# A change to a kernel

A Trainium2 kernel in Tile. Each change is traced through the code before it is run; then its result is given, and at the end why.

## The inputs

From the reference program:

~~~python
D_MODEL = 1024
BATCH = 1
SEQ = 256
DEPTH = 1
MEM_LEN = 256
D_CONV = D_MODEL
CONV_KERNEL = 31
D_SHORT = D_MODEL
SHORT_KERNEL = 3
D_POOL = D_MODEL
POOL_WINDOWS = (2, 4, 8, 16)
N_POOL_GROUPS = 4
POOL_GROUP = D_POOL // N_POOL_GROUPS
N_BRANCHES = 3
D_IN_PROJ = 2 * D_CONV + 3 * D_SHORT + D_POOL + N_BRANCHES * D_MODEL
N_XHEADS = 4
XHEAD_DIM = D_MODEL // N_XHEADS
N_EXPERTS = 32
TOP_K = 4
D_EXPERT = D_MODEL
SWIGLU_LIMIT = 7.0
SWIGLU_ALPHA = 1.702
EXPERT_BLOCK = 128
DEEPNORM_ALPHA = float((2 * DEPTH) ** 0.25)
DEEPNORM_BETA = float((8 * DEPTH) ** -0.25)
LN_EPS = 1e-5
kernel_name = "hybrid_conv_pool_xattn_moe_deepnorm"
~~~

The reference program's inputs, by name, type and shape:

~~~text
x: float32 [1, 256, 1024]
mem: float32 [1, 256, 1024]
mem_ln_g: float32 [1024]
mem_ln_b: float32 [1024]
w_in: float32 [1, 1024, 9216]
b_in: float32 [1, 9216]
conv_a_w: float32 [1, 31, 1024]
conv_a_b: float32 [1, 1024]
ln_a_g: float32 [1, 1024]
ln_a_b: float32 [1, 1024]
w_a_out: float32 [1, 1024, 1024]
b_a_out: float32 [1, 1024]
conv_b_w: float32 [1, 3, 1024]
w_b_out: float32 [1, 1024, 1024]
pool_w: float32 [1, 4, 256, 256]
pool_scale: float32 [1, 1024]
w_mix_out: float32 [1, 1024, 1024]
ln1_g: float32 [1, 1024]
ln1_b: float32 [1, 1024]
w_xq: float32 [1, 1024, 1024]
w_xk: float32 [1, 1024, 1024]
w_xv: float32 [1, 1024, 1024]
w_xo: float32 [1, 1024, 1024]
ln2_g: float32 [1, 1024]
ln2_b: float32 [1, 1024]
router_w: float32 [1, 1024, 32]
router_b: float32 [1, 32]
w_gu: float32 [1, 32, 1024, 2048]
b_gu: float32 [1, 32, 2048]
w_down: float32 [1, 32, 1024, 1024]
b_down: float32 [1, 32, 1024]
ln3_g: float32 [1, 1024]
ln3_b: float32 [1, 1024]
~~~

## The kernel

This version passes the check below. Parts that the changes do not touch are left out, as marked.

~~~python
from contextlib import ExitStack
from collections import deque
import numpy as np
import concourse.bass as bass
import concourse.tile as tile
from concourse import mybir
from concourse.bass import ds
from concourse._compat import with_exitstack
FP = mybir.dt.float32
FR = mybir.dt.float32r
BF = mybir.dt.bfloat16
I32 = mybir.dt.int32
AF = mybir.ActivationFunctionType
OP = mybir.AluOpType
AX = mybir.AxisListType.X
PSUM = bass.MemoryType.PSUM
D = 1024
T = 256
NE = 32
TAPS = 31
CAP = 64
# ... lines 22 to 26 left out
PC = {}
_n = 0
for _name, _w in (("b_in", 72), ("conv_a", 8 * TAPS), ("conv_a_b", 8), ("ln_a_g", 8), ("ln_a_b", 8),
                  ("b_a_out", 8), ("conv_b", 24), ("pool_scale", 8), ("inv", 64), ("mem_g", 8), ("mem_b", 8),
                  ("ln2_g", 8), ("ln2_b", 8), ("router", 256), ("router_b", 32), ("b_gu", 512)):
    PC[_name] = _n
    _n += _w
NPAR = _n
NPAR1 = PC["router"]
NATIVE_IN = (48, 49, 50, 51, 52, 53, 54, 55)
def dense_order():
# ... lines 38 to 46 left out
    for i in range(8):
        o += [("b_out", i), ("in", 56 + i), ("in", 64 + i)]
    o += [("in", 48 + i) for i in range(8)]
    o += [("xk", i) for i in range(8)]
    o += [("a_out", i) for i in range(8)]
    o += [("mix", (kp, h)) for h in range(2) for kp in range(4)]
    o += [("xv", (kp, 1)) for kp in range(4)]
    o += [("xq", i) for i in range(8)]
    o += [("xo", (0, 0)), ("xo", (0, 1)), ("xo", (1, 0)), ("xo", (1, 1)),
          ("xo", (2, 0)), ("xo", (3, 0)), ("xo", (2, 1)), ("xo", (3, 1))]
    return o
# ... lines 58 to 65 stand in the diff
        self._e, self._c, self._k = engine, clock, key
    def __getattr__(self, name):
        f = getattr(self._e, name)
        def call(*args, **kw):
            o = kw.get("out", args[0] if args else None)
            n = 1
            for x in o.shape[1:]:
                n *= x
            if self._k == "pe":
                rate = n / 2400.0
                if name == "transpose":
                    t = rate * 2
                else:
                    t = rate if args[1].dtype == FR else 4 * rate
            else:
                src = kw.get("in_", args[1] if len(args) > 1 else None)
                if name in ("bn_stats", "tensor_reduce"):
                    n = 1
                    for x in src.shape[1:]:
# ... lines 85 to 91 left out
def trunk(ctx, tc, xT, xn, mem, wd, wm, bdn, par, rows, out, upto=None):
    nc = tc.nc
    clock = {"pe": 6.0, "dve": 4.0, "step": 0, "hold": 0}
    ACT, POOL, SP = nc.scalar, nc.gpsimd, nc.sync
    PE, DVE = Paced(nc.tensor, clock, "pe"), Paced(nc.vector, clock, "dve")
    ctx.enter_context(tc.manual_schedule())
    perm = ctx.enter_context(tc.tile_pool(name="perm", bufs=1))
    ringA = ctx.enter_context(tc.tile_pool(name="ringA", bufs=1))
    dense = ExitStack()
    early = ExitStack()
    ep = early.enter_context(tc.tile_pool(name="early", bufs=1, side="right"))
    bp = dense.enter_context(tc.tile_pool(name="big", bufs=1))
    big = {k: None for k in range(9)}
    dp = dense.enter_context(tc.tile_pool(name="dense", bufs=1))
    pp = dense.enter_context(tc.tile_pool(name="dpsum", bufs=1, space=PSUM))
    def slot(k, shape, dt, name):
        return bp.tile(shape, dt, name=name, tag=f"b{k}")
    raw, whi, wlo = {}, {}, {}
    LOOK = 2
    def load(u):
# ... lines 112 to 124 stand in the diff
    load(0)
    SP.dma_start(out=x_raw[:, pieces[1]], in_=xT[:, pieces[1]])
    SP.dma_start(out=x_raw[:, pieces[2]], in_=xT[:, pieces[2]])
    load(1)
    pt = perm.tile([128, NPAR], FP, name="par")
    SP.dma_start(out=pt[:, :NPAR1], in_=par[:, :NPAR1])
    load(2)
    memn = ep.tile([128, 2, D], FP, name="memn", tag="e1")
    SP.dma_start(out=memn, in_=mem.rearrange("(c p) d -> p c d", p=128))
    def pc(name, j, n=1):
        return pt[:, PC[name] + j:PC[name] + j + n]
    jp = dp.tile([128, 128], I32, name="jp", tag="z5")
    POOL.iota(jp, pattern=[[1, 128]], base=0, channel_multiplier=-1)
    ident = perm.tile([128, 128], FP, name="ident")
    DVE.tensor_scalar(ident, jp, 0.0, None, op0=OP.is_equal)
    ones = perm.tile([128, 128], FP, name="ones")
    DVE.memset(ones, 1.0 / D)
    eps = perm.tile([128, 1], FP, name="eps")
    DVE.memset(eps, EPS)
    onesb = perm.tile([128, 128], BF, name="onesb")
    DVE.memset(onesb, 1.0)
    below = perm.tile([128, 128], BF, name="below")
    DVE.tensor_scalar(below, jp, 0.0, None, op0=OP.is_gt)
    slots = perm.tile([128, CAP], FP, name="slots")
    POOL.iota(slots, pattern=[[1, CAP]], base=1, channel_multiplier=0, allow_small_or_imprecise_dtypes=True)
    def split(hi, lo, src):
        ACT.activation(hi, src, AF.Copy)
        DVE.tensor_tensor(lo, src, hi, op=OP.subtract)
# ... lines 153 to 164 left out
    def tmp(name, dt=FP, w=T):
        return dp.tile([128, w], dt, name=name, tag="t1", bufs=6)
    def pd(name="pd"):
        return pp.tile([128, 512], FP, name=name, tag="pd", bufs=5)
    def ptile(name="pt"):
        return pp.tile([128, 512], FP, name=name, tag="pt", bufs=3)
# ... lines 171 to 184 left out
    def mm_tok(u, acc, hi, lo, rw, kp, first, last):
        for c in range(2):
            for k in range(2):
                kk = 2 * kp + k
# ... lines 189 to 210 left out
    def at(key, fn):
        later.setdefault(key, []).append(fn)
    def ln_rows(pool, j, **kw):
        r = pool.tile([128, 2, D], FP, name=f"rows{j}", **kw)
        for a in range(2):
            POOL.dma_start(out=r[:, a, :], in_=rows[2 * j + a:2 * j + a + 1, :].to_broadcast([128, D]))
        return r
    def ln_tiles(n):
        st = perm.tile([128, 2, 2, 6], FP, name=f"st{n}", tag="ln_st")
        mv = perm.tile([128, 2, 2], FP, name=f"mv{n}", tag="ln_mv")
        rs = perm.tile([128, 3, 2], FP, name=f"rs{n}", tag="ln_rs")
        return st, mv, rs
    def ln_part(t, c, h, st):
        DVE.bn_stats(out=st[:, c, h, :], in_=t[:, c, h * 512:(h + 1) * 512])
# ... lines 225 to 233 left out
    def ln_apply(o, t, c, mv, rs, g, b):
        DVE.scalar_tensor_tensor(t[:, c, :], t[:, c, :], mv[:, c, 0:1], g, op0=OP.subtract, op1=OP.mult)
        DVE.scalar_tensor_tensor(o[:, c, :], t[:, c, :], rs[:, 1, c:c + 1], b, op0=OP.mult, op1=OP.add)
    def ln_unit(o, t, c, mv, rs, act):
        if act:
            ACT.activation(o[:, c, :], t[:, c, :], AF.Identity, scale=rs[:, 1, c:c + 1], bias=rs[:, 2, c:c + 1])
        else:
            DVE.tensor_scalar(o[:, c, :], t[:, c, :], mv[:, c, 0:1], rs[:, 1, c:c + 1],
                              op0=OP.subtract, op1=OP.mult)
    def transposed(src, evac):
        for j in range(4):
            p = ptile("tr").rearrange("p (d t) -> p d t", d=2)
            for c in range(2):
                for d in range(2):
                    k = 2 * j + d
                    PE.transpose(p[:, d, c * 128:(c + 1) * 128], src[:, c, k * 128:(k + 1) * 128], ident)
            evac(j, p)
    def mem_norm():
        st, mv, rs = ln_tiles(0)
# ... lines 253 to 258 left out
    def mem_transpose():
        def ev(j, p):
            for d in range(2):
                k = 2 * j + d
                ACT.activation(memT[:, k, :], p[:, d, :], AF.Identity, scale=pc("mem_g", k), bias=pc("mem_b", k))
        transposed(memn, ev)
    upad = [ep.tile([128, TAPS - 1 + T], FP, name=f"u{i}") for i in range(8)]
    for i in range(8):
        POOL.memset(upad[i][:, :TAPS - 1], 0.0)
    def conv_tap(i, k):
        a, w = aconv[:, i, :], pc("conv_a", i * TAPS + k)
        if k == 0:
            DVE.tensor_scalar(a, upad[i][:, 0:T], w, pc("conv_a_b", i), op0=OP.mult, op1=OP.add)
        else:
            DVE.scalar_tensor_tensor(a, upad[i][:, k:k + T], w, a, op0=OP.mult, op1=OP.add)
    def conv_pair(i):
        for k in range(TAPS):
            bgadd(lambda k=k: (conv_tap(i, k), conv_tap(i + 1, k)))
    an_hi = an_lo = None
    csum = {}
    def conv_sum(i):
        if i == 0:
            csum["s"] = perm.tile([128, T], FP, name="csum", tag="lgT")
            DVE.tensor_tensor(csum["s"], aconv[:, 0], aconv[:, 1], op=OP.add)
        else:
            for j in range(2):
# ... lines 285 to 293 stand in the diff
            PE.matmul(box["p"], ones, src(), start=True, stop=True)
        def center():
            for h in range(2):
                s = slice(4 * h, 4 * h + 4)
                DVE.tensor_tensor(aconv[:, s], aconv[:, s], box["p"][:, None, :].to_broadcast([128, 4, T]),
                                  op=OP.subtract)
                ACT.activation(sq[:, s], aconv[:, s], AF.Square)
        def tree():
            DVE.tensor_tensor(sq[:, 0:2], sq[:, 0:2], sq[:, 2:4], op=OP.add)
            DVE.tensor_tensor(sq[:, 4:6], sq[:, 4:6], sq[:, 6:8], op=OP.add)
            DVE.tensor_tensor(sq[:, 0:2], sq[:, 0:2], sq[:, 4:6], op=OP.add)
            DVE.tensor_tensor(sq[:, 0], sq[:, 0], sq[:, 1], op=OP.add)
        def fin():
            std = tmp("std")
            ACT.activation(std, box["p"], AF.Sqrt, bias=eps)
            DVE.reciprocal(std, std)
            box["r"] = std
        def quarter(h):
            s = slice(2 * h, 2 * h + 2)
            DVE.tensor_tensor(aconv[:, s], aconv[:, s], box["r"][:, None, :].to_broadcast([128, 2, T]), op=OP.mult)
            for i in range(2 * h, 2 * h + 2):
                ACT.activation(sq[:, i, :], aconv[:, i, :], AF.Sigmoid, bias=pc("ln_a_b", i), scale=pc("ln_a_g", i))
                DVE.tensor_scalar(aconv[:, i, :], aconv[:, i, :], pc("ln_a_g", i), pc("ln_a_b", i),
                                  op0=OP.mult, op1=OP.add)
        def finish(h):
            s = slice(2 * h, 2 * h + 2)
# ... lines 320 to 336 left out
    def pool_in(c, p):
# ... lines 338 to 343 left out
        src, k, n = cur, 1, 0
        while k < win:
            dst = wpad[1 + n % 2]
            DVE.tensor_tensor(dst[:, :, PADW:], src[:, :, PADW:], src[:, :, PADW - k:PADW - k + T], op=OP.add)
            src, k, n = dst, 2 * k, n + 1
# ... lines 349 to 373 left out
        ACT.activation(t, p, AF.Identity, bias=pc("b_in", 24 + i))
# ... lines 375 to 388 left out
    state = {}
    def ev_q(i, p):
        h, j = divmod(i, 2)
        if j == 0:
            state["q", h] = dp.tile([128, 2, T], FP, name="q", tag=f"z{h % 2}")
        ACT.activation(state["q", h][:, j, :], p, AF.Copy, scale=1.0 / 16.0)
    def scores(h):
        q = state["q", h]
        sp = ptile("sc").rearrange("p (c m) -> p c m", c=2)
        for c in range(2):
            for kd in range(2):
                PE.matmul(sp[:, c, :], q[:, kd, c * 128:(c + 1) * 128], K[:, 2 * h + kd, :],
                          start=(kd == 0), stop=(kd == 1))
        mx = dp.tile([128, 4], FP, name="mx", tag="mx", bufs=2)
        DVE.tensor_reduce(out=mx[:, 0:2], in_=sp, axis=AX, op=OP.max, negate=True)
        pr = dp.tile([128, 2, T], FP, name="pr", tag=f"z{2 + h % 2}")
        for c in range(2):
            ACT.activation(pr[:, c, :], sp[:, c, :], AF.Exp, bias=mx[:, c:c + 1], accum_out=mx[:, 2 + c:3 + c])
        DVE.reciprocal(mx[:, 2:4], mx[:, 2:4])
        for c in range(2):
            DVE.tensor_scalar(pr[:, c, :], pr[:, c, :], mx[:, 2 + c:3 + c], None, op0=OP.mult)
        state["pr", h] = pr
    def prob_t(h):
        p = ptile("prT").rearrange("p (m t) -> p m t", m=2)
        for mc in range(2):
            for c in range(2):
                PE.transpose(p[:, mc, c * 128:(c + 1) * 128], state["pr", h][:, c, mc * 128:(mc + 1) * 128], ident)
        t = dp.tile([128, 2, T], FP, name="prTs", tag=f"z{4 + h % 2}")
        ACT.activation(t, p, AF.Copy)
        state["prT", h] = t
    def pv(h):
        t = state["prT", h]
        p = ptile("pv").rearrange("p (d t) -> p d t", d=2)
        for d in range(2):
            c0 = h * 256 + d * 128
# ... lines 424 to 436 stand in the diff
    def evac(u, kind, arg, p):
        if kind == "in":
            if arg < 8:
                state["pa"] = p
            elif arg < 16:
                i = arg - 8
                sg = sigm(p, arg, tmp("sg"))
                DVE.scalar_tensor_tensor(upad[i][:, TAPS - 1:], state["pa"], pc("b_in", i), sg,
                                         op0=OP.add, op1=OP.mult)
                if i % 2 == 1:
                    conv_pair(i - 1)
# ... lines 448 to 458 left out
            elif arg < 56:
                sigm(p, arg, state["sa"][:, arg - 48, :])
            elif arg < 64:
                sg = sigm(p, arg, tmp("sb"))
# ... lines 463 to 473 left out
        elif kind == "a_out":
            t = tmp("ya")
            DVE.scalar_tensor_tensor(t, p, pc("b_a_out", arg), state["sa"][:, arg, :], op0=OP.add, op1=OP.mult)
            DVE.tensor_tensor(m[:, arg, :], m[:, arg, :], t, op=OP.add)
            split_late(state["m_hi"][:, arg, :], state["m_lo"][:, arg, :], m[:, arg, :])
        elif kind == "xq":
            ev_q(arg, p)
    operand = {"in": lambda: (x_hi, x_lo, x_raw), "xk": lambda: (None, None, memT),
               "b_out": lambda: (bu_hi, bu_lo, None), "a_out": lambda: (an_hi, an_lo, None),
               "xq": lambda: (state["x1_hi"], state["x1_lo"], None)}
    def step(u):
# ... lines 485 to 490 left out
        run_pend()
        if kind in operand:
            p = mm_ch(u, *operand[kind]())
            clock["dve"] = max(clock["dve"], clock["pe"])
            evac(u, kind, arg, p)
        elif kind == "pool":
            mm_pool(u, arg)
        else:
            kp, h = arg
            if kp == 0:
                state["acc", h] = [pd("acc") for _ in range(2)]
# ... lines 502 to 508 stand in the diff
                        ACT.activation(state["V"][:, c, h * 512:(h + 1) * 512], acc[c], AF.Copy)
            else:
                hi, lo = (state["m_hi"], state["m_lo"]) if kind == "mix" else (state["o_hi"], state["o_lo"])
                mm_tok(u, acc, hi, lo, None, kp, kp == 0, kp == 3)
                if kp == 3:
                    if h == 0:
                        state["ln"] = ln_tiles(1 if kind == "mix" else 2)
                    for c in range(2):
                        residual(state["x1"], acc, h, c)
                        ln_part(state["x1"], c, h, state["ln"][0])
        clock["dve"] = max(clock["dve"], clock["pe"] - 3.0)
        for f in later.pop(("post", u), []):
            f()
        run_bg(clock["pe"] + SLACK)
    first = {ka: u for u, ka in enumerate(ORDER)}
    at(("post", first["in", 9]), mem_norm)
    at(("post", first["in", 12]), mem_transpose)
    for h in range(4):
        u = first["xq", 2 * h + 1]
        at(("post", u + 1), lambda h=h: scores(h))
        at(("post", u + 3), lambda h=h: prob_t(h))
        at(("post", u + 4), lambda h=h: pv(h))
    def ln1_tail():
        x1, (st, mv, rs), r = state["x1"], state["ln"], state["rows1"]
        ln_scale(None, st, mv, rs, False)
# ... lines 534 to 544 stand in the diff
        if i == 0:
            split_raw(0)
    split_raw(1)
# ... lines 548 to 613 stand in the diff
        return mq.tile([128, 512], FP, name=name, tag="mi", bufs=2)
    lq = misc("lg")
    for c in range(2):
        PE.transpose(lq[:, c * NE:(c + 1) * NE], lgT[:, c * 128:(c + 1) * 128], ident[:NE, :NE])
    sh = [128, 2, NE]
# ... lines 619 to 657 stand in the diff
    PE.matmul(pq[:, NE:2 * NE], below, selb[:, 1, :], start=False, stop=True)
# ... lines 659 to 682 stand in the diff
                k = 2 * j + d
                n = 0
                for part in (yh, yl):
                    for c in range(2):
# ... lines 687 to 712 stand in the diff
            PE.transpose(hT[:, q].rearrange("p a b -> p (a b)"), hs[:, q * 128:(q + 1) * 128], ident)
        hb = mw.tile([128, 4, 2, CAP], FP, name="hb", tag="hb", bufs=2)
        DVE.tensor_tensor(hb, hT, bias.rearrange("p (q h) -> p q h", h=2)[:, :, :, None]
                          .to_broadcast([128, 4, 2, CAP]), op=OP.add)
        sg = mw.tile([128, 4, CAP], FP, name="sg", tag="sg", bufs=2)
        DVE.tensor_scalar(hb[:, :, 0, :], hb[:, :, 0, :], LIMIT, None, op0=OP.min)
        ACT.activation(sg, hb[:, :, 0, :], AF.Sigmoid, scale=SWISH)
# ... lines 720 to 732 stand in the diff
        return hs
    def evac_y(ys, yp, po):
        ACT.activation(ys[po:po + 64, 0:512], yp[0:64, :], AF.Copy)
        DVE.tensor_copy(out=ys[po:po + 64, 512:1024], in_=yp[64:128, :])
    def hpt():
        return mq.tile([128, 512], FP, name="hp", tag="hp", bufs=2)
# ... lines 739 to 745 stand in the diff
                p = misc("sc")
                PE.matmul(p, GTp[:rows_, c, :], ys[:rows_, h * 512:(h + 1) * 512], start=True, stop=True)
# ... lines 748 to 766 stand in the diff
                p = misc("bd")
                PE.matmul(p, gT[:, c * 128:(c + 1) * 128], bd[:, h * 512:(h + 1) * 512], start=True, stop=True)
                o = acc[:, c, h * 512:(h + 1) * 512]
                DVE.scalar_tensor_tensor(o, o, ALPHA, p, op0=OP.mult, op1=OP.add)
# ... lines 771 to 777 stand in the diff
                ce = nc.values_load(cnt[0:1, ds(e, 1)], **kw)
                for j in range(1, T // CAP):
                    with tc.If(ce > CAP * j):
                        over_block(e, j, wv, bg)
    def over_block(e, j, wv, bg):
        col = mw.tile([128, 20], FP, name="col", tag="col")
        DVE.tensor_scalar(col[:, 0:2], posm[:, :, ds(e, 1)].rearrange("p c e -> p (c e)"), float(-CAP * j), None,
                          op0=OP.add)
        DVE.tensor_copy(out=col[:, 2:4], in_=gates[:, :, ds(e, 1)].rearrange("p c e -> p (c e)"))
        DVE.tensor_copy(out=col[:, 4:20], in_=bg[:, ds(e, 1), :].rearrange("p e n -> p (e n)"))
        G = mw.tile([128, 2, CAP], FR, name="G", tag="G", bufs=2)
        Gg = mw.tile([128, 2, CAP], FP, name="Gg", tag="Gg")
        s3 = [128, 2, CAP]
        DVE.tensor_tensor(G, col[:, 0:2][:, :, None].to_broadcast(s3), slots[:, None, :].to_broadcast(s3),
                          op=OP.is_equal)
        DVE.tensor_tensor(Gg, G, col[:, 2:4][:, :, None].to_broadcast(s3), op=OP.mult)
        xg = mw.tile([128, 8, CAP], FP, name="xgo", tag="act", bufs=2)
        p = misc("xgo").rearrange("p (d t) -> p d t", d=8)
        for k in range(8):
            n = 0
            for part in (yh, yl):
                for c in range(2):
                    PE.matmul(p[:, k, :], part[:, c, k * 128:(k + 1) * 128], G[:, c], start=(n == 0), stop=(n == 3))
                    n += 1
        for k in range(8):
            ACT.activation(xg[:, k, :], p[:, k, :], AF.Identity, scale=pc("ln2_g", k), bias=pc("ln2_b", k))
        p = misc("gto")
        for c in range(2):
            PE.transpose(p[:CAP, c * 128:(c + 1) * 128], Gg[:, c, :], ident)
        GT = mw.tile([CAP, 2, 128], FP, name="GTo", tag="GTo")
        ACT.activation(GT, p[:CAP, :T].rearrange("p (c t) -> p c t", c=2), AF.Copy)
        act = mw.tile([128, 8, CAP], FP, name="act", tag="act", bufs=2)
        def piece(u, k):
            w = new_ys("wo")
            SP.dma_start(out=w, in_=wv[ds(e, 1), u, :, k * 1024:(k + 1) * 1024].rearrange("e p c -> (e p) c"))
# ... lines 813 to 826 stand in the diff
    todo = []
# ... lines 828 to 882 stand in the diff
def row_units(w):
    return {(kp, h): np.ascontiguousarray(
        w[kp * 256:(kp + 1) * 256, h * 512:(h + 1) * 512].reshape(2, 128, 512).transpose(1, 0, 2)).reshape(128, 1024)
        for kp in range(4) for h in range(2)}
def pack(i):
    f = {k: np.asarray(v) for k, v in i.items()}
    x, mem = f["x"][0], f["mem"][0]
    src = {"in": col_units(f["w_in"][0]), "xk": col_units(f["w_xk"][0]), "xq": col_units(f["w_xq"][0]),
           "b_out": col_units(f["w_b_out"][0]), "a_out": col_units(f["w_a_out"][0]),
           "mix": row_units(f["w_mix_out"][0]), "xv": row_units(f["w_xv"][0]), "xo": row_units(f["w_xo"][0])}
    pw = f["pool_w"][0]
    pu = []
    for h in range(2):
        t = [pw[(4 * h + j) // 2].reshape(2, 128, 2, 128)[:, :, j % 2, :].transpose(1, 0, 2) for j in range(4)]
        pu.append(np.stack(t, axis=1).reshape(128, 1024))
# ... lines 898 to 907 stand in the diff
        return w.reshape(taps, 8, 128).transpose(2, 1, 0).reshape(128, 8 * taps)
    inv = np.zeros((4, 16), np.float32)
    for g, w in enumerate(WINS):
        inv[g] = 1.0 / np.minimum(np.arange(16) + 1, w)
    par = np.concatenate([
        col(f["b_in"][0], 72), chw(f["conv_a_w"][0], TAPS), col(f["conv_a_b"][0], 8), col(f["ln_a_g"][0], 8),
        col(f["ln_a_b"][0], 8), col(f["b_a_out"][0], 8), chw(f["conv_b_w"][0], 3), col(f["pool_scale"][0], 8),
        np.broadcast_to(inv.reshape(1, 64), (128, 64)), col(f["mem_ln_g"], 8), col(f["mem_ln_b"], 8),
        col(f["ln2_g"][0], 8), col(f["ln2_b"][0], 8),
        f["router_w"][0].reshape(8, 128, NE).transpose(1, 0, 2).reshape(128, 256),
        np.broadcast_to(f["router_b"][0], (128, NE)),
        f["b_gu"][0].reshape(NE, 2, 2, 4, 128).transpose(4, 0, 2, 3, 1).reshape(128, 512)], axis=1)
    rows = np.stack([f["ln1_g"][0], f["ln1_b"][0], f["ln2_g"][0], f["ln2_b"][0],
                     f["ln3_g"][0], f["ln3_b"][0]])
    return [("xT", xT), ("xn", x), ("mem", mem), ("wd", wd), ("wm", wm), ("bdn", f["b_down"][0]),
            ("par", par), ("rows", rows)]
def kernel(**inputs):
# ... lines 925 to 928 left out
    for name, a in pack(inputs):
        a = np.ascontiguousarray(a)
        arrays[f"in_{name}"] = a
        args.append(nc.dram_tensor(f"in_{name}", a.shape, mybir.dt.from_np(a.dtype), kind="ExternalInput").ap())
    args.append(nc.dram_tensor("out_0", (T, D), FP, kind="ExternalOutput").ap())
# ... lines 934 to 937 left out
~~~

## The check

Each version is built for the chip and then run in the instruction-level simulator with its race detector on. The run must end, and the outputs must be finite and agree with the reference within bounds. A version can fail by a data race, a semaphore race, a deadlock, NaN or inf, wrong values, a read of memory that it has not written, or a refusal by the build. The simulator fills memory that was never written with NaN and refuses most reads of bytes that still belong to an earlier tile. Tile gives a tile its slot at its first write; tiles of one tag take their slots in the order in which the code first writes them, while other ready work may be reordered; a deadlock over slots is found when the kernel is built.

## Change 1, to the kernel above

~~~diff
--- before.py
+++ after.py
@@ -58,8 +58,9 @@
 ORDER = dense_order()
 NU = len(ORDER)
 NATIVE = {u for u, (k, a) in enumerate(ORDER) if k in ("xk", "xv") or (k == "in" and a in NATIVE_IN)}
-RA, RB = 3, 4
-RING_AT = (40, 55, 70)
+RA, RB = 6, 10
+UW = 2048
+RING_AT = tuple(range(28, 28 + 4 * 2 * RA, 4))
 SLACK = 4
 class Paced:
     def __init__(self, engine, clock, key):
@@ -112,13 +113,15 @@
         raw[u] = dp.tile([128, D], FP, name="raw", tag="raw", bufs=3)
         SP.dma_start(out=raw[u], in_=wd[u])
     x_lo = slot(0, [128, 8, T], FR, "x_lo")
-    memT = slot(1, [128, 8, T], FP, "memT")
-    aconv = slot(2, [128, 8, T], FP, "aconv")
-    bu_hi = slot(3, [128, 8, T], FR, "bu_hi")
-    K = slot(4, [128, 8, T], FP, "K")
-    x_hi = slot(6, [128, 8, T], FR, "x_hi")
-    bu_lo = slot(7, [128, 8, T], FR, "bu_lo")
-    pooled = [slot(8, [128, 2, 4, T], FR, "pool0"), slot(5, [128, 2, 4, T], FR, "pool1")]
+    aconv = slot(1, [128, 8, T], FP, "aconv")
+    bu_hi = slot(2, [128, 8, T], FR, "bu_hi")
+    K = slot(3, [128, 8, T], FP, "K")
+    pool1 = slot(4, [128, 2, 4, T], FR, "pool1")
+    x_hi = slot(5, [128, 8, T], FR, "x_hi")
+    bu_lo = slot(6, [128, 8, T], FR, "bu_lo")
+    pool0 = slot(7, [128, 2, 4, T], FR, "pool0")
+    pooled = [pool0, pool1]
+    memT = slot(8, [128, 8, T], FP, "memT")
     x_raw = ep.tile([128, 8, T], FP, name="x_raw")
     pieces = (slice(0, 2), slice(2, 5), slice(5, 8))
     SP.dma_start(out=x_raw[:, pieces[0]], in_=xT[:, pieces[0]])
@@ -285,9 +288,9 @@
                 DVE.tensor_tensor(csum["s"], csum["s"], aconv[:, i + j], op=OP.add)
     def ln_a():
         nonlocal an_hi, an_lo
-        an_hi = slot(6, [128, 8, T], FR, "an_hi")
+        an_hi = slot(5, [128, 8, T], FR, "an_hi")
         an_lo = slot(0, [128, 8, T], FR, "an_lo")
-        sq = slot(3, [128, 8, T], FP, "sq")
+        sq = slot(2, [128, 8, T], FP, "sq")
         box = {}
         def red(src):
             box["p"] = ptile("mean")[:, :T]
@@ -424,13 +427,48 @@
             for mc in range(2):
                 PE.matmul(p[:, d, :], state["V"][:, mc, c0:c0 + 128], t[:, mc, :], start=(mc == 0), stop=(mc == 1))
         split(state["o_hi"][:, 2 * h:2 * h + 2, :], state["o_lo"][:, 2 * h:2 * h + 2, :], p)
+    rw = pt[:, PC["router"]:PC["router"] + 256].rearrange("p (k e) -> p k e", k=8)
+    spare = pt[:, PC["conv_a"]:PC["conv_a"] + 4 * NE].rearrange("p (b a e) -> p b a e", b=2, a=2)
+    swg = spare[:, 0]
+    def router_fold():
+        wb = tmp("wb").rearrange("p (k e) -> p k e", k=8)
+        sh3 = [128, 8, NE]
+        sw = tmp("sw")[:, :2 * NE].rearrange("p (a e) -> p a e", a=2)
+        DVE.tensor_tensor(wb, rw, pc("ln2_b", 0, 8)[:, :, None].to_broadcast(sh3), op=OP.mult)
+        DVE.tensor_tensor(rw, rw, pc("ln2_g", 0, 8)[:, :, None].to_broadcast(sh3), op=OP.mult)
+        for a, src in enumerate((rw, wb)):
+            DVE.tensor_reduce(out=sw[:, a, :], in_=src.rearrange("p k e -> p e k"), axis=AX, op=OP.add)
+        state["sw"] = sw
+    def router_sums():
+        p = ptile("sw")[:, :2 * NE].rearrange("p (a e) -> p a e", a=2)
+        PE.matmul(p, ones, state["sw"], start=True, stop=True)
+        DVE.tensor_scalar(swg[:, 0, :], p[:, 0, :], float(D), None, op0=OP.mult)
+        DVE.scalar_tensor_tensor(swg[:, 1, :], p[:, 1, :], float(D), pc("router_b", 0, NE), op0=OP.mult, op1=OP.add)
+    def router_half(h):
+        x1 = state["x1"]
+        if h == 0:
+            state["lp"] = ptile("lgT")
+        for j in (2 * h, 2 * h + 1):
+            p = ptile("tr").rearrange("p (d t) -> p d t", d=2)
+            for d in range(2):
+                for c in range(2):
+                    k = 2 * j + d
+                    PE.transpose(p[:, d, c * 128:(c + 1) * 128], x1[:, c, k * 128:(k + 1) * 128], ident)
+            t = dp.tile([128, 2, T], FP, name="rT", tag=f"z{j}")
+            ACT.activation(t[:, 0], p[:, 0], AF.Copy)
+            DVE.tensor_copy(out=t[:, 1], in_=p[:, 1])
+            for d in range(2):
+                k = 2 * j + d
+                PE.matmul(state["lp"][:NE, :T], rw[:, k, :], t[:, d], start=(k == 0), stop=(k == 7))
     def residual(base, acc, h, c):
         s = slice(h * 512, (h + 1) * 512)
         DVE.scalar_tensor_tensor(base[:, c, s], base[:, c, s], ALPHA, acc[c], op0=OP.mult, op1=OP.add)
     ring = {}
-    def ring_load(n, pool, tag):
-        ring[n] = pool.tile([128, 4096], FP, name="ring", tag=tag)
-        SP.dma_start(out=ring[n], in_=wm[n])
+    def ring_load(n, pool, tag, parts=1):
+        ring[n] = pool.tile([128, UW], FP, name="ring", tag=tag)
+        w = UW // parts
+        return [lambda i=i: SP.dma_start(out=ring[n][:, i * w:(i + 1) * w], in_=wm[n, :, i * w:(i + 1) * w])
+                for i in range(parts)]
     def sigm(p, arg, o):
         ACT.activation(o, p, AF.Sigmoid, bias=pc("b_in", arg))
         return o
@@ -502,7 +540,7 @@
             acc = state["acc", h]
             if kind == "xv":
                 if arg == (0, 0):
-                    state["V"] = slot(5, [128, 2, D], FP, "V")
+                    state["V"] = slot(4, [128, 2, D], FP, "V")
                 mm_tok(u, acc, None, None, memT, kp, kp == 0, kp == 3)
                 if kp == 3:
                     for c in range(2):
@@ -534,11 +572,14 @@
         for c in range(2):
             ln_apply(x1, x1, c, mv, rs, r[:, 0, :], r[:, 1, :])
     def ln1_transpose():
-        hi = slot(2, [128, 8, T], FR, "x1_hi")
-        lo = slot(3, [128, 8, T], FR, "x1_lo")
+        hi = slot(1, [128, 8, T], FR, "x1_hi")
+        lo = slot(2, [128, 8, T], FR, "x1_lo")
         state["x1_hi"], state["x1_lo"] = hi, lo
         transposed(state["x1"], lambda j, p: split(hi[:, 2 * j:2 * j + 2, :], lo[:, 2 * j:2 * j + 2, :], p))
     at(("post", first["mix", (3, 1)]), ln1_tail)
+    at(("post", first["mix", (1, 0)]), router_fold)
+    at(("post", first["mix", (3, 0)]), router_sums)
+    at(("post", first["xo", (2, 1)]), lambda: router_half(0))
     at(("post", first["xq", 0] - 1), ln1_transpose)
     for i, s in enumerate(pieces):
         split(x_hi[:, s], x_lo[:, s], x_raw[:, s])
@@ -548,66 +589,59 @@
     for u in range(NU):
         kind, arg = ORDER[u]
         if u in RING_AT:
-            n = RING_AT.index(u)
-            ring_load(n, ringA, f"ra{n}")
+            n, i = divmod(RING_AT.index(u), 2)
+            if i == 0:
+                halves = ring_load(n, ringA, f"ra{n}", 2)
+            halves[i]()
         if u == 12:
             SP.dma_start(out=pt[:, NPAR1:], in_=par[:, NPAR1:])
         if (kind, arg) == ("in", 40):
             m = ep.tile([128, 8, T], FP, name="m", tag="e1")
         if (kind, arg) == ("in", 48):
-            state["sa"] = slot(8, [128, 8, T], FP, "sa")
+            state["sa"] = slot(7, [128, 8, T], FP, "sa")
         if (kind, arg) == ("a_out", 0):
             flush_bg()
-            state["m_hi"] = slot(3, [128, 8, T], FR, "m_hi")
-            state["m_lo"] = slot(7, [128, 8, T], FR, "m_lo")
+            state["m_hi"] = slot(2, [128, 8, T], FR, "m_hi")
+            state["m_lo"] = slot(6, [128, 8, T], FR, "m_lo")
         if (kind, arg) == ("mix", (0, 0)):
             early.close()
             mp = ctx.enter_context(tc.tile_pool(name="moep", bufs=1, side="right", reuse_waits="tile"))
-            state["x1"] = slot(8, [128, 2, D], FP, "x1")
+            state["x1"] = slot(7, [128, 2, D], FP, "x1")
             POOL.dma_start(out=state["x1"], in_=xn.rearrange("(c p) d -> p c d", p=128))
             state["rows1"] = ln_rows(bp, 0, tag="b0")
         if (kind, arg) == ("xq", 0):
-            state["o_hi"] = slot(6, [128, 8, T], FR, "o_hi")
-            state["o_lo"] = slot(7, [128, 8, T], FR, "o_lo")
+            state["rows2"] = ln_rows(bp, 1, tag="b8")
+            state["o_hi"] = slot(5, [128, 8, T], FR, "o_hi")
+            state["o_lo"] = slot(6, [128, 8, T], FR, "o_lo")
         step(u)
     acc = mp.tile([128, 2, D], FP, name="acc")
     yh = mp.tile([128, 2, D], FR, name="yh")
     yl = mp.tile([128, 2, D], FR, name="yl")
     x1, (st, mv, rs) = state["x1"], state["ln"]
     ln_scale(None, st, mv, rs, True)
+    router_half(1)
+    lgT = perm.tile([NE, T], FP, name="lgT", tag="lgT")
+    ACT.activation(lgT, state["lp"][:NE, :T], AF.Copy)
+    ln_unit(acc, x1, 1, mv, rs, True)
+    lbase = spare[:, 1]
     for c in range(2):
-        ln_unit(acc, x1, c, mv, rs, c == 1)
-    x2T = [dp.tile([128, 4, T], FP, name="x2T", tag="raw", bufs=3) for _ in range(2)]
-    def ev_x2(j, p):
-        for d in range(2):
-            k = 2 * j + d
-            o = x2T[k // 4][:, k % 4, :]
-            if d == 0:
-                ACT.activation(o, p[:, d, :], AF.Identity, scale=pc("ln2_g", k), bias=pc("ln2_b", k))
-            else:
-                DVE.tensor_scalar(o, p[:, d, :], pc("ln2_g", k), pc("ln2_b", k), op0=OP.mult, op1=OP.add)
-    transposed(acc, ev_x2)
-    rw = pt[:, PC["router"]:PC["router"] + 256].rearrange("p (k e) -> p k e", k=8)
-    lp = pd("lgT")
-    for k in range(8):
-        PE.matmul(lp[:NE, :T], rw[:, k, :], x2T[k // 4][:, k % 4, :], start=(k == 0), stop=(k == 7))
-    lgT = perm.tile([NE, T], FP, name="lgT", tag="lgT")
-    ACT.activation(lgT, lp[:NE, :T], AF.Copy)
+        DVE.scalar_tensor_tensor(lbase[:, c, :], swg[:, 0, :], rs[:, 2, c:c + 1], swg[:, 1, :], op0=OP.mult, op1=OP.add)
+    ln_unit(acc, x1, 0, mv, rs, False)
     for c in range(2):
-        split(yh[:, c, :], yl[:, c, :], acc[:, c, :])
+        ACT.activation(yh[:, c, :], acc[:, c, :], AF.Copy)
+    r2 = state["rows2"]
     dense.close()
     ringB = ctx.enter_context(tc.tile_pool(name="ringB", bufs=1, reuse_waits="tile"))
     mw = ctx.enter_context(tc.tile_pool(name="moew", bufs=1, reuse_waits="tile"))
     mq = ctx.enter_context(tc.tile_pool(name="mpsum", bufs=1, space=PSUM, reuse_waits="tile"))
     NR = RA + RB
-    NW = NE * 6
+    NW = NE * 12
     def fetch(n):
         if n < NW and n not in ring:
             k = n % NR
-            if k < RA:
-                ring_load(n, ringA, f"ra{k}")
-            else:
-                ring_load(n, ringB, f"rb{k - RA}")
+            pool, tag = (ringA, f"ra{k}") if k < RA else (ringB, f"rb{k - RA}")
+            for f in ring_load(n, pool, tag, 2 if n == NW - 1 else 1):
+                f()
     for n in range(NR):
         fetch(n)
     def misc(name="mi"):
@@ -619,39 +653,41 @@
     def rt(name, dt=FP, shape=None):
         return mw.tile(shape or sh, dt, name=name)
     lg = rt("lg")
-    DVE.tensor_tensor(lg, lq[:, :2 * NE].rearrange("p (c e) -> p c e", c=2),
-                      pc("router_b", 0, NE)[:, None, :].to_broadcast(sh), op=OP.add)
+    for c in range(2):
+        DVE.scalar_tensor_tensor(lg[:, c, :], lq[:, c * NE:(c + 1) * NE], rs[:, 1, c:c + 1], lbase[:, c, :],
+                                 op0=OP.mult, op1=OP.add)
     m8 = rt("m8", shape=[128, 2, 8])
     for c in range(2):
         DVE.max(out=m8[:, c, :], in_=lg[:, c, :])
-    ngm = rt("ngm", shape=[128, 2])
-    DVE.tensor_scalar(ngm, m8[:, :, 0], -1.0, None, op0=OP.mult)
-    ex = rt("ex")
-    for c in range(2):
-        ACT.activation(ex[:, c, :], lg[:, c, :], AF.Exp, bias=ngm[:, c:c + 1])
     v4 = m8[:, :, 3:4].to_broadcast(sh)
-    gt = rt("gt")
-    DVE.tensor_tensor(gt, lg, v4, op=OP.is_gt)
     PADE = 16
     eqp = [rt(f"eq{i}", shape=[128, 2, PADE + NE]) for i in range(3)]
     for t in eqp:
         POOL.memset(t[:, :, :PADE], 0.0)
     eq = eqp[0][:, :, PADE:]
     DVE.tensor_tensor(eq, lg, v4, op=OP.is_equal)
+    gt = rt("gt")
+    DVE.tensor_tensor(gt, lg, v4, op=OP.is_gt)
+    ngm = rt("ngm", shape=[128, 2])
+    left = rt("left", shape=[128, 2])
+    between = [lambda: DVE.tensor_scalar(ngm, m8[:, :, 0], -1.0, None, op0=OP.mult),
+               lambda: DVE.tensor_reduce(out=left, in_=gt, axis=AX, op=OP.add),
+               lambda: None,
+               lambda: DVE.tensor_scalar(left, left, -1.0, 4.0, op0=OP.mult, op1=OP.add), lambda: None]
     src, k, n = eqp[0], 1, 0
     while k < NE:
         dst = eqp[1 + n % 2]
         DVE.tensor_tensor(dst[:, :, PADE:], src[:, :, PADE:], src[:, :, PADE - k:PADE - k + NE], op=OP.add)
+        between[n]()
         src, k, n = dst, 2 * k, n + 1
-    left = rt("left", shape=[128, 2])
-    DVE.tensor_reduce(out=left, in_=gt, axis=AX, op=OP.add)
-    DVE.tensor_scalar(left, left, -1.0, 4.0, op0=OP.mult, op1=OP.add)
+    ex = rt("ex")
+    for c in range(2):
+        ACT.activation(ex[:, c, :], lg[:, c, :], AF.Exp, bias=ngm[:, c:c + 1])
     sel = rt("sel")
     DVE.tensor_tensor(sel, src[:, :, PADE:], left[:, :, None].to_broadcast(sh), op=OP.is_le)
     DVE.tensor_tensor(sel, sel, eq, op=OP.mult)
-    DVE.tensor_tensor(sel, sel, gt, op=OP.add)
     selb = rt("selb", BF)
-    DVE.tensor_copy(out=selb, in_=sel)
+    DVE.tensor_tensor(selb, sel, gt, op=OP.add)
     pq = misc("pos")
     PE.matmul(pq[:, 0:NE], below, selb[:, 0, :], start=True, stop=True)
     PE.matmul(pq[:, NE:2 * NE], onesb, selb[:, 0, :], start=True, stop=False)
@@ -659,24 +695,28 @@
     PE.matmul(pq[:, 2 * NE:3 * NE], onesb, selb[:, 0, :], start=True, stop=False)
     PE.matmul(pq[:, 2 * NE:3 * NE], onesb, selb[:, 1, :], start=False, stop=True)
     posm = rt("posm")
-    DVE.scalar_tensor_tensor(posm, pq[:, :2 * NE].rearrange("p (c e) -> p c e", c=2), 1.0, sel,
+    DVE.scalar_tensor_tensor(posm, pq[:, :2 * NE].rearrange("p (c e) -> p c e", c=2), 1.0, selb,
                              op0=OP.add, op1=OP.mult)
     gates = rt("gates")
-    DVE.tensor_tensor(ex, ex, sel, op=OP.mult)
-    DVE.tensor_reduce(out=left, in_=ex, axis=AX, op=OP.add)
-    DVE.reciprocal(left, left)
-    DVE.tensor_tensor(gates, ex, left[:, :, None].to_broadcast(sh), op=OP.mult)
     cnt = rt("cnt", I32, [1, NE + 1])
-    DVE.tensor_copy(out=cnt[:, :NE], in_=pq[0:1, 2 * NE:3 * NE])
-    cmx = rt("cmx", FP, [1, 1])
-    DVE.tensor_reduce(out=cmx, in_=pq[0:1, 2 * NE:3 * NE], axis=AX, op=OP.max)
-    DVE.tensor_copy(out=cnt[:, NE:], in_=cmx)
+    cmx = rt("cmx", FP, [1, NE])
+    def finish_routing():
+        DVE.tensor_copy(out=cmx, in_=pq[0:1, 2 * NE:3 * NE])
+        DVE.tensor_tensor(ex, ex, selb, op=OP.mult)
+        DVE.tensor_reduce(out=left, in_=ex, axis=AX, op=OP.add)
+        DVE.reciprocal(left, left)
+        DVE.tensor_tensor(gates, ex, left[:, :, None].to_broadcast(sh), op=OP.mult)
+        DVE.tensor_copy(out=cnt[:, :NE], in_=cmx)
+        DVE.tensor_reduce(out=cmx[:, 0:1], in_=cmx, axis=AX, op=OP.max)
+        DVE.tensor_copy(out=cnt[:, NE:], in_=cmx[:, 0:1])
     def gather(g):
         G = mw.tile([128, 2, 4, CAP], FR, name="G", tag="G", bufs=2)
         s4 = [128, 2, 4, CAP]
         DVE.tensor_tensor(G, posm[:, :, 4 * g:4 * g + 4][:, :, :, None].to_broadcast(s4),
                           slots[:, None, None, :].to_broadcast(s4), op=OP.is_equal)
-        xg = mw.tile([128, 8, 4 * CAP], FP, name="xg", tag="xg", bufs=2)
+        if g == 0:
+            finish_routing()
+        xg = [mw.tile([128, 8, 2 * CAP], FP, name="xg", tag="xg", bufs=3) for _ in range(2)]
         for j in range(4):
             p = misc("xgp").rearrange("p (d t) -> p d t", d=2)
             for d in range(2):
@@ -687,26 +727,31 @@
                         PE.matmul(p[:, d, :], part[:, c, k * 128:(k + 1) * 128],
                                   G[:, c].rearrange("p a b -> p (a b)"), start=(n == 0), stop=(n == 3))
                         n += 1
-            for d in range(2):
-                k = 2 * j + d
-                ACT.activation(xg[:, k, :], p[:, d, :], AF.Identity, scale=pc("ln2_g", k), bias=pc("ln2_b", k))
+            for a in range(2):
+                for d in range(2):
+                    k = 2 * j + d
+                    i, o = p[:, d, a * 128:(a + 1) * 128], xg[a][:, k, :]
+                    if a == 0:
+                        ACT.activation(o, i, AF.Identity, scale=pc("ln2_g", k), bias=pc("ln2_b", k))
+                    else:
+                        DVE.tensor_scalar(o, i, pc("ln2_g", k), pc("ln2_b", k), op0=OP.mult, op1=OP.add)
+        return xg, G
+    def spread(g, G):
+        s4 = [128, 2, 4, CAP]
         Gg = mw.tile(s4, FP, name="Gg", tag="Gg")
         DVE.tensor_tensor(Gg, G, gates[:, :, 4 * g:4 * g + 4][:, :, :, None].to_broadcast(s4), op=OP.mult)
-        gts = []
         p = misc("gtp").rearrange("p (a c t) -> p a c t", a=2, c=2)
         for a in range(2):
             for c in range(2):
                 PE.transpose(p[:, a, c, :], Gg[:, c, 2 * a:2 * a + 2, :].rearrange("p a b -> p (a b)"), ident)
         GT = mw.tile([128, 2, 2, 128], FP, name="GT", tag="GT", bufs=2)
         ACT.activation(GT, p, AF.Copy)
-        return xg, GT
-    def up_half(hp, xs, w, kh, ks, base):
+        return GT
+    def up_part(hp, xs, w, ks):
         wv = w.rearrange("p (k h c) -> p k h c", h=2, c=512)
-        for k in ks:
-            kk = kh * 4 + k
+        for i, kk in enumerate(ks):
             for h in range(2):
-                PE.matmul(hp[64 * h:64 * h + 64, :], xs(kk), wv[:, k - base, h, :],
-                          start=(kk == 0), stop=(kk == 7))
+                PE.matmul(hp[64 * h:64 * h + 64, :], xs(kk), wv[:, i, h, :], start=(kk == 0), stop=(kk == 7))
     def act_half(hs, bias, act, b):
         hT = mq.tile([128, 4, 2, CAP], FP, name="hT", tag="hT", bufs=2)
         for q in range(4):
@@ -720,13 +765,11 @@
         DVE.tensor_scalar(hb[:, :, 1, :], hb[:, :, 1, :], LIMIT, -LIMIT, op0=OP.min, op1=OP.max)
         DVE.scalar_tensor_tensor(hb[:, :, 1, :], hb[:, :, 1, :], 1.0, hb[:, :, 0, :], op0=OP.add, op1=OP.mult)
         DVE.tensor_tensor(act[:, 4 * b:4 * b + 4, :], hb[:, :, 1, :], sg, op=OP.mult)
-    def down(yp, act, w, j, ks, base):
+    def down(yp, act, w, fs):
         wv = w.rearrange("p (k h c) -> p k h c", h=2, c=512)
-        for k in ks:
-            f = 4 * j + k
+        for i, f in enumerate(fs):
             for h in range(2):
-                PE.matmul(yp[64 * h:64 * h + 64, :], act[:, f, :], wv[:, k - base, h, :],
-                          start=(f == 0), stop=(f == 7))
+                PE.matmul(yp[64 * h:64 * h + 64, :], act[:, f, :], wv[:, i, h, :], start=(f == 0), stop=(f == 7))
     def evac_h(hp):
         hs = mw.tile([128, 512], FP, name="hs", tag="hs", bufs=2)
         ACT.activation(hs, hp, AF.Copy)
@@ -739,7 +782,7 @@
     def ypt():
         return mq.tile([128, 512], FP, name="yp", tag="yp", bufs=2)
     def new_ys(name="ys"):
-        return mw.tile([128, D], FP, name=name, tag="ys", bufs=2)
+        return mw.tile([128, D], FP, name=name, tag="ys")
     def scatter(GTp, ys, rows_):
         for c in range(2):
             for h in range(2):
@@ -748,19 +791,16 @@
                 o = acc[:, c, h * 512:(h + 1) * 512]
                 DVE.tensor_tensor(o, o, p, op=OP.add)
     groups = {0: gather(0)}
-    r2 = [new_ys("r2") for _ in range(2)]
-    for a in range(2):
-        POOL.dma_start(out=r2[a], in_=rows[2 + a:3 + a, :].to_broadcast([128, D]))
+    for c in range(2):
+        for a in range(2):
+            POOL.tensor_tensor(acc[:, c, :], acc[:, c, :], r2[:, a, :], op=OP.add if a else OP.mult)
+    bd = mw.tile([NE, D], FP, name="bd", tag="ys")
+    POOL.dma_start(out=bd, in_=bdn)
     def acc_init():
-        for a in range(2):
-            for c in range(2):
-                DVE.tensor_tensor(acc[:, c, :], acc[:, c, :], r2[a], op=OP.mult if a == 0 else OP.add)
-        bd = mw.tile([NE, D], FP, name="bd", tag="ys", bufs=2)
-        POOL.dma_start(out=bd, in_=bdn)
         gp = misc("gT")
         for c in range(2):
             PE.transpose(gp[:NE, c * 128:(c + 1) * 128], gates[:, c, :], ident)
-        gT = lgT
+        gT = perm.tile([NE, T], FP, name="gT", tag="lgT")
         ACT.activation(gT, gp[:NE, :T], AF.Copy)
         for c in range(2):
             for h in range(2):
@@ -771,7 +811,7 @@
     def overflow():
         kw = dict(min_val=0, max_val=T, skip_runtime_bounds_check_because="a count of tokens")
         top = nc.values_load(cnt[0:1, NE:NE + 1], **kw)
-        wv = wm.rearrange("(e u) p c -> e u p c", u=6)
+        wv = wm.rearrange("(e u) p c -> e u p c", u=12)
         bg = pt[:, PC["b_gu"]:PC["b_gu"] + 512].rearrange("p (e n) -> p e n", e=NE)
         with tc.If(top > CAP):
             with tc.For_i(0, NE, 1) as e:
@@ -813,14 +853,12 @@
             return w
         for b in range(2):
             hp = hpt()
-            for kh in range(2):
-                for k in range(4):
-                    up_half(hp, lambda kk: xg[:, kk, :], piece(2 * b + kh, k), kh, [k], k)
+            for k in range(8):
+                up_part(hp, lambda kk: xg[:, kk, :], piece(4 * b + k // 2, k % 2), [k])
             act_half(evac_h(hp), col[:, 4 + 8 * b:12 + 8 * b], act, b)
         yp = ypt()
-        for f in range(2):
-            for k in range(4):
-                down(yp, act, piece(4 + f, k), f, [k], k)
+        for f in range(8):
+            down(yp, act, piece(8 + f // 2, f % 2), [f])
         ys = new_ys("yo")
         evac_y(ys, yp, 0)
         scatter(GT, ys, CAP)
@@ -828,55 +866,75 @@
     ys = None
     for e in range(NE):
         g, i = divmod(e, 4)
+        n0 = 12 * e
         if e == NE // 2:
             for f in todo:
                 f()
             todo = []
             overflow()
-        xg, GT = groups[g]
-        xs = lambda kk: xg[:, kk, i * CAP:(i + 1) * CAP]
+        xgs, G = groups[g]
+        xs = lambda kk: xgs[i // 2][:, kk, (i % 2) * CAP:(i % 2 + 1) * CAP]
         act = mw.tile([128, 8, CAP], FP, name="act", tag="act", bufs=2)
         hp0, hp1 = hpt(), hpt()
-        n0 = 6 * e
-        for kh in range(2):
-            up_half(hp0, xs, ring[n0 + kh], kh, range(4), 0)
-            fetch(n0 + kh + NR)
+        def up(hp, b, q):
+            n = n0 + 4 * b + q
+            up_part(hp, xs, ring[n], (2 * q, 2 * q + 1))
+            fetch(n + NR)
+        def dn(q):
+            n = n0 + 8 + q
+            down(yp, act, ring[n], (2 * q, 2 * q + 1))
+            fetch(n + NR)
+        for q in range(4):
+            up(hp0, 0, q)
         hs0 = evac_h(hp0)
-        up_half(hp1, xs, ring[n0 + 2], 0, range(4), 0)
-        fetch(n0 + 2 + NR)
+        if i == 0:
+            GT = spread(g, G)
+        up(hp1, 1, 0)
+        up(hp1, 1, 1)
         act_half(hs0, pc("b_gu", e * 16, 8), act, 0)
-        up_half(hp1, xs, ring[n0 + 3], 1, range(4), 0)
-        fetch(n0 + 3 + NR)
+        up(hp1, 1, 2)
+        up(hp1, 1, 3)
         hs1 = evac_h(hp1)
         yp = ypt()
-        down(yp, act, ring[n0 + 4], 0, range(0, 2), 0)
+        dn(0)
         act_half(hs1, pc("b_gu", e * 16 + 8, 8), act, 1)
-        down(yp, act, ring[n0 + 4], 0, range(2, 4), 0)
-        fetch(n0 + 4 + NR)
+        dn(1)
         if e == 0:
             acc_init()
         for f in todo:
             f()
         todo = []
-        if i == 2 and g + 1 < NE // 4:
+        if i == 3 and g + 1 < NE // 4:
             groups[g + 1] = gather(g + 1)
-        down(yp, act, ring[n0 + 5], 1, range(4), 0)
-        fetch(n0 + 5 + NR)
+        if e == NE - 1:
+            last = [[hpt() if c else misc("last") for h in range(2)] for c in range(2)]
+            for c in range(2):
+                for h in range(2):
+                    PE.matmul(last[c][h], ident, acc[:, c, h * 512:(h + 1) * 512], start=True, stop=False)
+        dn(2)
+        dn(3)
         if e % 2 == 0:
             ys = new_ys()
         evac_y(ys, yp, 64 * (e % 2))
-        if e % 2 == 1:
+        if e % 2 == 1 and e < NE - 1:
             todo.append(lambda GT=GT, ys=ys, a=i // 2: scatter(GT[:, a], ys, 128))
-    for f in todo:
-        f()
-    r3 = ln_rows(mw, 2, tag="xg", bufs=2)
+    r3 = [mw.tile([128, D], FP, name="rows3", tag="xg", bufs=3) for _ in range(2)]
+    for a in range(2):
+        POOL.dma_start(out=r3[a], in_=rows[4 + a:5 + a, :].to_broadcast([128, D]))
     st, mv, rs = ln_tiles(3)
     for c in range(2):
         for h in range(2):
-            ln_part(acc, c, h, st)
+            p = last[c][h]
+            PE.matmul(p, GT[:, 1, c, :], ys[:, h * 512:(h + 1) * 512], start=False, stop=True)
+            DVE.bn_stats(out=st[:, c, h, :], in_=p)
         ln_scale(c, st, mv, rs, False)
-        ln_apply(acc, acc, c, mv, rs, r3[:, 0, :], r3[:, 1, :])
-        SP.dma_start(out=out[c * 128:(c + 1) * 128, :], in_=acc[:, c, :])
+    for c in range(2):
+        for h in range(2):
+            s = slice(h * 512, (h + 1) * 512)
+            o = acc[:, c, s]
+            DVE.scalar_tensor_tensor(o, last[c][h], mv[:, c, 0:1], r3[0][:, s], op0=OP.subtract, op1=OP.mult)
+            DVE.scalar_tensor_tensor(o, o, rs[:, 1, c:c + 1], r3[1][:, s], op0=OP.mult, op1=OP.add)
+            SP.dma_start(out=out[c * 128:(c + 1) * 128, s], in_=o)
 def col_units(w):
     n = w.shape[1] // 128
     return np.asarray(w).reshape(8, 128, n, 128).transpose(2, 1, 0, 3).reshape(n, 128, 1024)
@@ -898,10 +956,10 @@
     src["pool"] = pu
     wd = np.stack([src[k][a] for k, a in ORDER])
     xT = np.ascontiguousarray(x.T.reshape(8, 128, T).transpose(1, 0, 2))
-    gu = f["w_gu"][0].reshape(NE, 2, 4, 128, 2, 2, 512)
-    gu = gu.transpose(0, 5, 1, 3, 2, 4, 6).reshape(NE, 4, 128, 4096)
-    dn = f["w_down"][0].reshape(NE, 2, 4, 128, 1024).transpose(0, 1, 3, 2, 4).reshape(NE, 2, 128, 4096)
-    wm = np.concatenate([gu, dn], axis=1).reshape(NE * 6, 128, 4096)
+    gu = f["w_gu"][0].reshape(NE, 4, 2, 128, 2, 2, 512)
+    gu = gu.transpose(0, 5, 1, 3, 2, 4, 6).reshape(NE, 8, 128, UW)
+    dn = f["w_down"][0].reshape(NE, 4, 2, 128, 1024).transpose(0, 1, 3, 2, 4).reshape(NE, 4, 128, UW)
+    wm = np.concatenate([gu, dn], axis=1).reshape(NE * 12, 128, UW)
     def col(v, n):
         return np.asarray(v).reshape(n, 128).T
     def chw(w, taps):
~~~

### Trace

1. Hunks in order.
- Constants: `RA, RB = 6, 10`, `UW = 2048`, `RING_AT` from 28 in steps of 4.
- Slot tags b0..b8 renumbered; memT moves to b8, and `an_hi` and `sq` follow the renumbering.
- New `spare`, `swg`, `router_fold`, `router_sums`, `router_half`, with `rw` moved up to them; `ring_load` in parts.
- V, x1_hi, x1_lo, sa, m_hi, m_lo, x1, o_hi, o_lo retagged; `rows2` goes into b8.
- Tail of the dense part: router moved, `split(yh, yl, acc)` replaced by one ACT copy.
- Routing reordered, `selb` takes the place of the final `sel`, `finish_routing` added.
- Gather gives two xg tiles; `spread` is new; up, down and ring indices go to 12 units per expert.
- POOL applies r2; bd and gT move; overflow uses `u=12`; the last expert accumulates in PSUM; the output is written in halves; `pack` is reshaped.

2. Is the ring indexed consistently? `range(28, 28 + 48, 4)` gives 28, 32, ..., 72: twelve entries. `divmod` gives (0,0), (0,1), ..., (5,1), so units 0 to 5 each get both halves in ra0..ra5. `fetch(0..5)` then skips and 6..15 load rb0..rb9. In expert 0, `up(hp0, 0, 0)` reads ring[0] and fetches 16, with 16 % 16 = 0, so ra0. For expert 16, n0 = 192 and dn(3) reads 203. In expert 31, n0 = 372 and dn(3) reads 383 = NW - 1, which was loaded in two parts. The counts agree.

3. Does `pack` match? `gu` reshaped (NE, 4, 2, 128, 2, 2, 512) is (e, q, k, p, h, b, c). The transpose (0,5,1,3,2,4,6) gives e, b, q, p, k, h, c. `up_part` reads `(k h c)` of unit 4b + q with kk = 2q, 2q + 1, which matches. `dn` has e, q, p, k, 1024, so units 8 + q with f = 2q, 2q + 1. In overflow, up piece k uses unit 4b + k//2, half k%2; down uses 8 + f//2, half f%2. Both agree.

4. Do renumbered slots collide? Old 1 to new 8, 2 to 1, 3 to 2, 4 to 3, 5 to 4, 6 to 5, 7 to 6, 8 to 7. The map is one to one. pool1 is in 4 and V in 4; x_hi, an_hi, o_hi in 5; bu_lo, m_lo, o_lo in 6; pool0, sa, x1 in 7. The only new tenant is rows2 in b8 after memT. memT is last read by the xv units, which precede xq 0 in `dense_order`, and rows2 is requested at xq 0. The sequence holds.

5. Does `spare` destroy conv taps still wanted? It covers 128 of the 248 conv_a columns. The taps come from background work, and `flush_bg()` stands at `("a_out", 0)`. `router_sums` runs after mix (3,0), later, so those reads are all issued before it. The router columns of `pt` arrive at u == 12, well before the fold.

6. Is the router algebra right? `wb` is taken from `rw` before `rw` is scaled by g. With `ones` = 1/D, the matmul times D gives partition sums. swg0 is the sum of g·w, swg1 the sum of b·w plus router_b. `lbase` = swg0·rs2 + swg1, and `lg` = rs1·(x1·gw) + lbase. This needs rs2 = -mean·rstd. `ln_scale` is left out, but `ln_unit` uses rs[:,2] as the bias beside scale rs[:,1], which fixes that meaning.

7. Is x1 ready in `router_half(0)`? The order is xo (2,0), (3,0), (2,1), (3,1). The residual for h = 0 comes at (3,0); the half runs after (2,1), reading columns 0 to 511. The second half follows the residual for h = 1. `lp` stays live in one `pt` bank while the "tr" tiles use the other two. Its group starts once at k = 0, and the transposes go to other banks, so no clearing of its written-bits arises. This relies on a freed slot being chosen rather than strict rotation; the scheduler takes slots from a free pool.

8. Next is the tail: who fills `yh` and `yl`? The allocations remain:
`yh = mp.tile([128, 2, D], FR, name="yh")`, `yl = mp.tile([128, 2, D], FR, name="yl")`.
Before, `split(yh[:, c, :], yl[:, c, :], acc[:, c, :])` wrote both, since `split` does `ACT.activation(hi, src, AF.Copy)` and `DVE.tensor_tensor(lo, src, hi, op=OP.subtract)`. Now the loop has only `ACT.activation(yh[:, c, :], acc[:, c, :], AF.Copy)`. Is the subtraction moved further down? Candidates are the routing block, the `between` list, `finish_routing`, `gather`, and the stretch before `groups = {0: gather(0)}`. `between` holds ngm, left, an empty lambda, left, an empty lambda. `finish_routing` writes cmx, ex, left, gates, cnt. `gather` writes G and xg. None names `yl` as an output. The omitted lines lie before the allocation or in helpers, and the new version's whole stretch from allocation to gather is printed.

9. Who reads it? In `gather(0)`, `for part in (yh, yl): for c in range(2): PE.matmul(p[:, d, :], part[:, c, k * 128:(k + 1) * 128], G[:, c]..., start=(n == 0), stop=(n == 3))`. With j = 0, d = 0, k = 0: n = 0, 1 read yh; n = 2 reads `yl[:, 0, 0:128]`, a stationary operand with no writer. It is unconditional and precedes every expert. The tile lies in `moep`, opened after `early.close()` on the right side, so those bytes are untouched or belong to an earlier tile. Either way the read itself is the fault; any NaN would come after it.

10. Remaining places, briefly. `r2` is in `bp`, used after `dense.close()`. POOL reads it after the ring loads are issued; Tile makes a release depend on all accessors, but how a closed pool treats a late read is not on the printed lines. POOL's operands acc and r2 are SBUF, so legal. On yh against acc: the ACT copy reads acc before POOL multiplies it, and Tile tracks that. `last` takes both hp and both mi banks at expert 31, after `todo` is drained; dn(2), dn(3) use yp only, so no further mi or hp tile is needed. The ident matmul starts each group and the GT matmul closes it in its own bank.

11. Space: ring B grows 16 KiB, ys drops 4 KiB, xg drops from 16 to 12 KiB. The total cannot be formed from the printed lines.

12. Weighing. The late read of `r2` and the space total are only possibilities. The forecast is a read of memory with no write behind it.

Verdict before the run: it reads memory that it has not written, or goes out of bounds (chance of passing: 3 in 100).

### Result

The version deadlocked.

~~~text
DeadlockException: Deadlock detected!
Tile G_6657 (needed by I-6632, BassTileConditionalBlock from kernel.py::816) is waiting for a slot of tag 'G' (without tag= or offset=, a tile's tag is its name) of pool 'moew' (bufs=2); only 1 of that tag's slots is held (by G_6543), but this control-flow block can't start until as many are free as its body uses.
If the tiles on a line above must be live at the same time, raise bufs= for their tag or give some of them another tag.
  line 992, in kernel: with tile.TileContext(nc) as tc:
~~~

## Trying a fix

The conditional block needs slots of tag 'G' (bufs=2, pool 'moew'), but G_6543 holds one. `gather(4)` runs at e = 15 and writes G. The change moved G's multiply by `gates` into `spread`, called after `hs0 = evac_h(hp0)` of e = 16. `overflow()` stands at the top of e = 16, so that block waits for a slot whose last reader follows it. `over_block` writes G for j = 1, 2, 3, so its body uses both slots. The repair must finish `spread(4, G)` before `overflow()`; GT is no tag of the body, and a separate tag would cost space. Other groups keep their place. The change also dropped `yl`'s only writer, which step 8 found; `split` is restored before `dense.close()`, ahead of POOL's rewrite of `acc`.

~~~diff
--- before.py
+++ after.py
@@ -629,5 +629,5 @@
     ln_unit(acc, x1, 0, mv, rs, False)
     for c in range(2):
-        ACT.activation(yh[:, c, :], acc[:, c, :], AF.Copy)
+        split(yh[:, c, :], yl[:, c, :], acc[:, c, :])
     r2 = state["rows2"]
     dense.close()
@@ -872,4 +872,5 @@
                 f()
             todo = []
+            GT = spread(g, groups[g][1])
             overflow()
         xgs, G = groups[g]
@@ -888,5 +889,5 @@
             up(hp0, 0, q)
         hs0 = evac_h(hp0)
-        if i == 0:
+        if i == 0 and e != NE // 2:
             GT = spread(g, G)
         up(hp1, 1, 0)
~~~

At e = 16 every reader of G now precedes the block, so both slots come free; Gg and the mi tile are released too, and only GT and the two xg tiles live across it. No tile is added. `yl` is written before the first gather. What remains is the late read of `r2`, whose bytes ring B likely reuses, and the single ys slot in the overflow body; both look ordered by tile releases, so a pass is likely. Chance of passing: 80 in 100.

The patched version passed the check.

The run confirms that the block can now start and that the version as a whole passes; it was not run on a chip. The patch cures the wait. It gives up the place of `spread` behind `evac_h(hp0)` at e = 16. A tag of its own for the `G` of `over_block`, as the message offers, would be another way, so "The repair must finish `spread(4, G)` before `overflow()`" is too strict. "only GT and the two xg tiles live across it" is false: `acc`, `gates` and loaded ring units do too. The `split` hunk is not proven alone.

## Why change 1 failed

A control-flow block starts only when as many slots of each tag are free as the tiles first written in its body use, so a tile whose slot the body needs must have had its last reader before the block; here the body uses both slots of `G`. The message states this rule. Before the change, `gather` formed `Gg` and `GT` itself, so `G` had no reader left when `overflow()` began.

On a chip. The build stops while the instructions are being ordered, so no program exists and nothing reaches a chip.

The trace in hindsight. No step visited the pairing of `spread` with `overflow()`. Step 1 listed `spread` as new and overflow only as `u=12`; step 3 checked overflow's piece indices and went no further. Step 10's "Remaining places, briefly" took up `r2` and `last` but never the life of `G`. No step asked what moving the `Gg` multiply out of `gather` does to that life.

Steps 8 and 9 describe a real second fault: `yl` has a reader and no writer. The patched version does not have it, since `split(yh[:, c, :], yl[:, c, :], acc[:, c, :])` is back. How that fault alone would be reported is not run. Step 12 weighed that read only against `r2` and the space total, and its forecast was wrong.

These counts stand: sixteen ring slots, units 0 to 383, and 16 KiB more for ring B.

To carry over. When a change moves a tile's last reader later, list every control-flow block now between its write and that reader, and check whether the block's body uses more slots of the same tag than stay free. Rank a fault found at build above one found in simulation.
